# A change to a kernel

A Trainium2 kernel in raw Bass. Each change is traced through the code before it is run; then its result is given, and at the end why.

## The inputs

From the reference program:

~~~python
D_MODEL = 1024
BATCH = 1
SEQ = 512
DEPTH = 2
DEC_BATCH = 8
DEC_SEQ = 16
PAST_LEN = 1024
CHUNK = 64
N_HEADS = 16
HEAD_DIM = D_MODEL // N_HEADS
SB_BLOCK = 128
POOL_WINDOWS = (2, 4, 8, 16)
N_POOL_GROUPS = len(POOL_WINDOWS)
POOL_GROUP = D_MODEL // N_POOL_GROUPS
POOL_MAX = max(POOL_WINDOWS)
D_FF = ((8 * D_MODEL // 3 + 255) // 256) * 256
PLE_DIM = 256
N_POOL = (DEPTH + 1) // 2
N_SB = DEPTH // 2
ALPHA = (2.0 * DEPTH) ** 0.25
BETA = (8.0 * DEPTH) ** -0.25
LN_EPS = 1e-5
SB_SCALE = 1.0 / math.sqrt(HEAD_DIM)
kernel_name = "streaming_pool_stickbreak_hybrid"
_drawn_inputs = setup_inputs
def setup_inputs(seed: int = 0) -> dict:
    key = jax.random.key(seed)
    ks = jax.random.split(key, 20)
    nrm = jax.random.normal
    f32 = jnp.float32
    return {
        "x_prompt": nrm(ks[0], (BATCH, SEQ, D_MODEL), f32),
        "x_sample": nrm(ks[1], (DEC_BATCH, DEC_SEQ, D_MODEL), f32),
        "cache_k": nrm(ks[2], (N_SB, DEC_BATCH, PAST_LEN, N_HEADS, HEAD_DIM), f32),
        "cache_v": nrm(ks[3], (N_SB, DEC_BATCH, PAST_LEN, N_HEADS, HEAD_DIM), f32),
        "state_pool": nrm(ks[4], (N_POOL, DEC_BATCH, POOL_MAX - 1, D_MODEL), f32),
        "p_prompt": nrm(ks[5], (DEPTH, BATCH, SEQ, PLE_DIM), f32),
        "p_sample": nrm(ks[6], (DEPTH, DEC_BATCH, DEC_SEQ, PLE_DIM), f32),
        "ln_g": 1.0 + 0.02 * nrm(ks[7], (DEPTH, 4, D_MODEL), f32),
        "ln_b": 0.02 * nrm(ks[8], (DEPTH, 4, D_MODEL), f32),
        "ffn_w1": nrm(ks[9], (DEPTH, 2, D_MODEL, D_FF), f32) * D_MODEL ** -0.5,
        "ffn_w3": nrm(ks[10], (DEPTH, 2, D_MODEL, D_FF), f32) * D_MODEL ** -0.5,
        "ffn_w2": nrm(ks[11], (DEPTH, 2, D_FF, D_MODEL), f32) * (D_FF ** -0.5 * BETA),
        "pool_w": nrm(ks[12], (N_POOL, N_POOL_GROUPS, POOL_GROUP, POOL_GROUP), f32) * (POOL_GROUP ** -0.5 * BETA),
        "pool_scale": 1.0 + 0.02 * nrm(ks[13], (N_POOL, D_MODEL), f32),
        "sb_w_in": nrm(ks[14], (N_SB, D_MODEL, 3 * D_MODEL), f32) * D_MODEL ** -0.5,
        "sb_w_out": nrm(ks[15], (N_SB, D_MODEL, D_MODEL), f32) * (D_MODEL ** -0.5 * BETA),
        "ple_w_gate": nrm(ks[16], (DEPTH, D_MODEL, D_MODEL), f32) * D_MODEL ** -0.5,
        "ple_b_gate": 0.02 * nrm(ks[17], (DEPTH, D_MODEL), f32),
        "ple_w_proj": nrm(ks[18], (DEPTH, PLE_DIM, D_MODEL), f32) * (PLE_DIM ** -0.5 * BETA),
    }
def setup_inputs(seed=0):
    import zlib
    import numpy as np
    out = dict(_drawn_inputs(seed))
    spreads = {}
    factors = {'pool_scale': 23.673, 'ple_b_gate': 27.28}
    for name, (base, spread) in spreads.items():
        noise = np.random.default_rng([zlib.crc32(name.encode()), seed]).standard_normal(out[name].shape)
        drawn = base * np.exp(spread * noise) if base else spread * noise
        out[name] = __import__('jax').numpy.asarray(drawn.astype(out[name].dtype))
    for name, factor in factors.items():
        out[name] = (out[name] * factor).astype(out[name].dtype)
    return out
~~~

## The kernel

This version passes the check below. Parts that the changes do not touch are left out, as marked.

~~~python
from contextlib import ExitStack
import concourse.bass as bass
from concourse import mybir
P = 128
D_MODEL = 1024
SEQ = 512
DEPTH = 2
DEC_BATCH = 8
DEC_SEQ = 16
PAST = 1024
HEADS = 16
HEAD_DIM = D_MODEL // HEADS
WINDOWS = (2, 4, 8, 16)
PREV = max(WINDOWS) - 1
# ... lines 15 to 20 left out
TOKENS = SEQ + DEC_BATCH * DEC_SEQ
TILES = TOKENS // P
PROMPT_TILES = SEQ // P
HALF = TOKENS // 2
# ... lines 25 to 27 left out
PAIRS = HEADS // 2
SLOT = 12
EXT = PREV + SEQ + DEC_BATCH * (PREV + DEC_SEQ)
SEG = PREV + DEC_SEQ
KEY_BLOCKS = PAST // P
F32 = mybir.dt.float32
F32R = mybir.dt.float32r
I32 = mybir.dt.int32
# ... lines 36 to 49 stand in the diff
        self.n, self.half, self.pairs, self.then = n, half, pairs, then
        self.base = {}
        self.landed = 0
        self.after = None
def plan_stages():
    stages = []
    def add(kind, chunks=(0, 0), **more):
# ... lines 57 to 62 left out
    for layer in range(DEPTH):
        pool = layer % 2 == 0
        last = layer == DEPTH - 1
# ... lines 66 to 85 left out
        after = [s for s in stages[stages.index(st) + 1:] if s.chunks[0]]
        st.after = after[0].chunks if after else None
# ... lines 88 to 118 left out
def streaming_trunk(nc, x_prompt, x_sample, cache_k, cache_v, state_pool, p_prompt, p_sample, ln_g, ln_b, ffn_w1,
# ... lines 120 to 125 left out
    with ExitStack() as ctx:
        def sb(name, shape, dt=F32):
            return ctx.enter_context(nc.sbuf_tensor(name, shape, dt))
        def sem(name):
            return ctx.enter_context(nc.semaphore(name))
# ... lines 131 to 133 left out
        w_hi = sb("w_hi", [P, 2, SLOT, P], F32R)
        w_lo = sb("w_lo", [P, 2, SLOT, P], F32R)
        act = sb("act", [P, TOKENS])
        ident = sb("ident", [P, P])
        ident_r = sb("ident_r", [P, P], F32R)
        neg_tri = sb("neg_tri", [P, P])
        neg_ones = sb("neg_ones", [P, P])
        mask_f = sb("mask_f", [P, 2, P])
# ... lines 142 to 148 stand in the diff
        rstd = sb("rstd", [P, TILES])
        gate_b = sb("gate_b", [P, DEPTH, DC])
# ... lines 151 to 157 stand in the diff
        def place(where, name, shape, dt=F32, at=None):
            nbytes = 4
            for n in shape[1:]:
                nbytes *= n
            start = used.get(where.name, 0) if at is None else at
            used[where.name] = start + nbytes
            assert used[where.name] <= sizes[where.name], (name, used[where.name], sizes[where.name])
            base = nc.lookup_mls(where.name).memorylocations[0].addr
            return nc.alloc_sbuf_tensor_at(name, shape, dt, offset=base + start)
# ... lines 167 to 170 left out
        win = [place(at_xt, f"win{n}", [P, EXT + 1]) for n in range(2)]
        g_b = place(at_gb, "g_b", [P, D_MODEL])
        b_b = place(at_gb, "b_b", [P, D_MODEL])
        q_t = place(at_gb, "q_t", [P, TOKENS], at=0)
        k_t = place(at_gb, "k_t", [P, TOKENS])
        k_tok = place(at_gb, "k_tok", [P, TILES, P])
        h_hi = place(at_arena, "h_hi", [P, FH, TOKENS], F32R)
        h_lo = place(at_arena, "h_lo", [P, FH, TOKENS], F32R)
# ... lines 179 to 194 stand in the diff
        const_step = sem("const_step")
        const_r = sem("const_r")
        x_loaded = sem("x_loaded")
# ... lines 198 to 231 left out
        k_loaded = [sem("k_loaded0"), sem("k_loaded1")]
        v_loaded = [sem("v_loaded0"), sem("v_loaded1")]
        aux_full = [sem("aux_full_a"), sem("aux_full_v")]
        aux_free = [sem("aux_free_a"), sem("aux_free_v")]
        q_blk_zero = sem("q_blk_zero")
        q_blk_done = sem("q_blk_done")
        z_full = sem("z_full")
# ... lines 239 to 245 stand in the diff
        ot_act = sem("ot_act")
        ot_dve = sem("ot_dve")
        kv_stored = sem("kv_stored")
# ... lines 249 to 252 left out
        def block_source(st, s, i):
# ... lines 254 to 269 left out
            col = bass.ds(i * P, P)
# ... lines 271 to 285 left out
        kc = cache_k[0].rearrange("b (k p) h d -> p b k (h d)", p=P)
        vc = cache_v[0].rearrange("b (k p) h d -> p b k (h d)", p=P)
        def attend_pool(pool, st):
            after(pool, evac_dve, st.base["evac_dve"])
            pool.memset(q_blk[:], 0.0).then_inc(q_blk_zero, 1)
            k_out = new_k_prompt[0, 0].rearrange("(t p) h d -> p t (h d)", p=P)
            v_out = new_v_prompt[0, 0].rearrange("(t p) h d -> p t (h d)", p=P)
            ks_out = new_k_sample[0].rearrange("b s h d -> (b s) (h d)")
# ... lines 294 to 318 stand in the diff
            b = st.base
            def mm(out, w, xx, start=False):
# ... lines 321 to 328 stand in the diff
                aux_wait(i, 1)
                for n, (s, chunks) in enumerate(parts):
                    for half in range(2):
                        ins = products(s, chunks, moving(xt_hi), moving(xt_lo), (6, 7), first=(n == 0),
                                       last=(n == len(parts) - 1), only=(half,))
                        if n == len(parts) - 1:
                            ins.then_inc(aux_full[half], 1)
            def project_q(i):
                uses[:] = [0, 0]
                pe.wait_ge(w_split, b["w"] + 2 * i + 1)
                project(i, [(0, [(c, c) for c in range(8)])])
            def project_v(i):
                pe.wait_ge(w_split, b["w"] + 2 * i + 2)
                project(i, [(0, [(8 + c, c) for c in range(4)]), (1, [(c, 4 + c) for c in range(4)])])
            def project_k(i):
# ... lines 344 to 350 stand in the diff
                ins.then_inc(aux_full[0], 1)
                aux_wait(i, 1)
                pe.transpose(ps[:, 7, 0:P], src[:, SEQ:], ident[:]).then_inc(aux_full[1], 1)
# ... lines 354 to 367 stand in the diff
                    z = ps[:, u % 4, :]
                    if UNITS[u][0] == "p":
                        _, h, part = UNITS[u]
                        rows = slice(HEAD_DIM * h, HEAD_DIM * (h + 1))
                        blocks = {0: [(3, 0, 0), (2, P, 0), (4, 3 * P, 1)], 1: [(1, 0, 0)], 2: [(0, 0, 0)]}[part]
                        first = True
                        for kb, at, mask in blocks:
                            stop = TOKENS if kb == 4 else SEQ
                            n = stop - kb * P
                            mm(z[:, at:at + n], k_t[rows, kb * P:(kb + 1) * P], q_t[rows, kb * P:stop], start=first)
                            ins = mm(z[:, at:at + P], ident_r[:], mask_r[:, mask, :])
                            first = False
                    else:
# ... lines 381 to 399 stand in the diff
                        ins = mm(z[:, 0:n], neg_tri[:], sp[:, at:at + n])
                        kb3, kb2, kb1 = sp[:, 0:P], sp[:, P:3 * P], sp[:, 512:896]
                        later = {0: [(2 * P, 3 * P, kb3)], 1: [(P, 3 * P, kb2), (2 * P, 3 * P, kb3)],
                                 2: [(P, 4 * P, kb1), (2 * P, 4 * P, kb2), (3 * P, 4 * P, kb3)]}[part]
                        for lo, hi, src in later:
# ... lines 405 to 419 stand in the diff
                    if UNITS[u][0] == "p":
                        _, h, part = UNITS[u]
                        rows = slice(HEAD_DIM * h, HEAD_DIM * (h + 1))
                        v = lambda kb: v_tok[:, kb, rows]
                        if part == 0:
                            mm(ps[rows, 4, 3 * P:4 * P], v(3), w[:, 0:P], start=True)
                            mm(ps[rows, 4, 2 * P:4 * P], v(2), w[:, P:3 * P])
                            ins = mm(ps[rows, 5, 0:P], v(4), w[:, 3 * P:4 * P], start=True)
                        elif part == 1:
                            ins = mm(ps[rows, 4, P:4 * P], v(1), w[:, 0:3 * P])
                        else:
                            ins = mm(ps[rows, 4, :], v(0), w)
# ... lines 432 to 459 stand in the diff
            project_q(0)
            project_v(0)
            project_k(0)
            to_tokens(0, v_t, 2)
            to_tokens(0, k_t, 3)
            pair_of_heads(0, False, False)
            with pe.Fori(1, PAIRS - 1) as i:
# ... lines 467 to 470 left out
        def _(sp):
            for t in range(PROMPT_TILES):
                sp.dma_start(x[:, t, :], xp[:, t, :]).then_inc(x_loaded, 16)
            sp.dma_start(x[:, PROMPT_TILES, :], xs).then_inc(x_loaded, 16)
            def load_blocks(st, i, wait=True):
                for s in range(2):
                    if wait:
                        sp.wait_ge(w_split, st.base["w"] + 2 * i + s - 1)
                    for c0, n, src in block_source(st, s, i):
                        sp.dma_start(w_raw[:, s, c0:c0 + n, :], src).then_inc(w_loaded[s], 16)
# ... lines 481 to 498 stand in the diff
                if st.kind != "attention":
                    if st.base["w"] == 0:
                        load_blocks(st, 0, wait=False)
                    with sp.Fori(1 if st.base["w"] == 0 else 0, iterations(st)) as i:
# ... lines 503 to 516 left out
        def _(pool):
# ... lines 518 to 526 left out
            def load_gb(st):
                for dst, src in ((g_b, ln_g), (b_b, ln_b)):
                    row = src[st.layer, st.n:st.n + 1, :]
                    pool.dma_start(dst[:, :], row.broadcast_to([P, D_MODEL])).then_inc(gb_loaded, 16)
# ... lines 531 to 535 left out
            load_gb(norms[0])
            load_p(0)
            pool.memset(ident[:], 0.0)
# ... lines 539 to 545 stand in the diff
            link(pool.affine_select(out=ident[:], in_=ident[:], compare_op=ALU.not_equal, fill=1.0, base=0,
                                    pattern=[[-1, P]], channel_multiplier=1))
            link(pool.affine_select(out=neg_tri[:], in_=neg_tri[:], compare_op=ALU.is_ge, fill=0.0, base=0,
                                    pattern=[[-1, P]], channel_multiplier=1))
            link(pool.affine_select(out=mask_f[:], in_=mask_f[:], compare_op=ALU.is_gt, fill=MASKED, base=0,
                                    pattern=[[0, 2], [1, P]], channel_multiplier=-1))
            own = mask_f[:, 1, :].rearrange("p (b s) -> p b s", s=DEC_SEQ)
# ... lines 553 to 555 left out
            for st in stages:
# ... lines 557 to 575 left out
                    after(pool, up_full, b["up_full"])
                    pool.dma_start(state_t[:, :], state_pool[0].rearrange("b r d -> (b r) d")).then_inc(state_loaded, 16)
                    pool.memset(ext[:, :, 0:PREV], 0.0).then_inc(ext_zero, 1)
# ... lines 579 to 585 stand in the diff
            pool.wait_ge(pool_stored, 16 * (1 + DEC_BATCH))
            pool.wait_ge(kv_stored, 64 * PAIRS)
            pool.wait_ge(y_stored, 32)
        @block.scalar
        def _(se):
            def cvt(st, n, s, landed_at):
                k = st.chunks[s]
                se.wait_ge(w_loaded[s], landed_at)
                se.activation(w_hi[:, s, 0:k, :], w_raw[:, s, 0:k, :], ACT.Copy).then_inc(w_hi_done, 1)
# ... lines 595 to 601 left out
            first = next(s for s in stages if s.chunks[0])
            for st in stages:
                b = st.base
                if st.kind == "norm":
                    for t in range(TILES + 1):
# ... lines 607 to 609 left out
                        if t >= 1 and st.then != "none":
# ... lines 611 to 614 left out
                            if st.then == "split":
                                se.activation(xt_hi[:, :, n * P:(n + 1) * P],
                                              tile.rearrange("p (c t) -> p c t", t=P), ACT.Copy).then_inc(x_hi_done, 1)
                            elif n < PROMPT_TILES:
                                se.activation(ext[:, :, PREV + n * P:PREV + (n + 1) * P],
                                              tile.rearrange("p (c t) -> p c t", t=P), ACT.Copy).then_inc(x_hi_done, 1)
                            else:
                                for q in range(2):
                                    cc = slice(4 * q, 4 * q + 4)
                                    own = ext[:, cc, PREV + SEQ:].rearrange("p c (b s) -> p c b s", s=SEG)
# ... lines 625 to 631 left out
                elif st.kind == "window":
                    se.wait_ge(state_full, 1)
                    for q in range(2):
                        own = ext[:, 4 * q:4 * q + 4, PREV + SEQ:].rearrange("p c (b s) -> p c b s", s=SEG)
# ... lines 636 to 638 left out
                    for c in range(DC):
                        se.wait_ge(d_done, b["d_done"] + c + 1)
                        se.activation(h_hi[:, c, 0:SEQ], ext[:, c, PREV:PREV + SEQ], ACT.Copy)
                        own = ext[:, c, PREV + SEQ:].rearrange("p (b s) -> p b s", s=SEG)
                        se.activation(h_hi[:, c, SEQ:].rearrange("p (b s) -> p b s", s=DEC_SEQ), own[:, :, PREV:],
                                      ACT.Copy).then_inc(d_hi_done, 1)
                elif st.kind == "ple":
                    for c in range(PLE // P):
                        se.wait_ge(pt_full, b["pt_full"] + c + 1)
                        se.activation(p_hi[:, c, :], ps[:, 4 + 2 * c:6 + 2 * c, :].rearrange("p b n -> p (b n)")[:, 0:TOKENS],
                                      ACT.Copy).then_inc(pt_hi_done, 1)
                elif st.kind == "pair":
                    def pair(i, last):
# ... lines 652 to 657 left out
                        dst = act[:, :].rearrange("p (t n) -> p t n", t=2)
                        if st.what == "ffn":
                            se.activation(dst, gate, ACT.Silu).then_inc(act_done, 1)
                        else:
                            se.activation(dst, gate, ACT.Sigmoid,
                                          bias=gate_b[:, st.layer, bass.ds(i, 1)]).then_inc(act_done, 1)
                        next_cvt(st, i, 0, last)
                        if st.what == "ffn":
                            se.wait_ge(prod_done, b["prod_done"] + i + 1)
                            se.activation(h_hi[:, bass.ds(i, 1), :], act[:, :].rearrange("p (a n) -> p a n", a=1),
                                          ACT.Copy).then_inc(h_hi_done, 1)
# ... lines 669 to 684 left out
                elif st.kind == "tile":
                    def tiles(i, last):
                        for s in range(2):
                            se.wait_ge(acc_full, b["acc_full"] + 2 * i + s + 1)
                            if st.half == 0:
                                src = ps[:, 4 + 2 * s:6 + 2 * s, 0:HALF]
                                dst = y_t[:, bass.ds(2 * i + s, 1), :].rearrange("p a (t n) -> p (a t) n", t=2)
                                if st.what == "pool":
                                    se.activation(dst, src, ACT.Copy, scale=scale_p[:, bass.ds(2 * i + s, 1)]).then_inc(evac_act, 1)
                                else:
                                    se.activation(dst, src, ACT.Copy, scale=0.5 if st.what == "down" else 1.0).then_inc(evac_act, 1)
                            next_cvt(st, i, s, last)
                    if st.what == "pool":
                        se.wait_ge(small_loaded, 32)
                    with se.Fori(0, DC // 2 - 1) as i:
                        tiles(i, False)
# ... lines 701 to 707 stand in the diff
                        se.activation(dst, src, ACT.Copy, scale=scale).then_inc(aux_free[0], 1)
                    def weights(i, u):
                        se.wait_ge(s_full, NU * i + u + 1)
# ... lines 711 to 717 stand in the diff
                                n = cols_of(u)
                                e = e_buf[:, u % 2, 0:n]
                                se.wait_ge(na_done, NU * i + u + 1)
                                se.activation(e, e, ACT.Exp).then_inc(el_done, 1)
                                se.wait_ge(el_done, 2 * (NU * i + u) + 1)
# ... lines 723 to 743 stand in the diff
                            aux(i + 1, 4, k_tok[:, 0:4, :], tiled=True)
                    se.preload_act_table_set("natural_log_exp_and_others")
                    aux(0, 0, q_t[:, 0:HALF], SCALE, HALF)
                    aux(0, 1, v_t[:, 0:HALF], 1.0, HALF)
                    aux(0, 2, k_t[:, 0:HALF], 1.0, HALF)
                    aux(0, 3, v_tok[:, 0:4, :], tiled=True)
                    aux(0, 4, k_tok[:, 0:4, :], tiled=True)
# ... lines 751 to 753 left out
                    se.wait_ge(ot_dve, PAIRS)
                    for c in range(DC):
                        se.activation(xt_hi[:, c, :], o_t[:, c, :], ACT.Copy).then_inc(x_hi_done, 1)
# ... lines 757 to 759 left out
        def _(ve):
# ... lines 761 to 765 left out
            def cvt(n, s, k):
                ve.wait_ge(w_hi_done, n + 1)
                ve.tensor_tensor(w_lo[:, s, 0:k, :], w_raw[:, s, 0:k, :], w_hi[:, s, 0:k, :].bitcast(F32),
                                 ALU.subtract).then_inc(w_split, 1)
# ... lines 770 to 774 left out
            first = next(s for s in stages if s.chunks[0])
# ... lines 776 to 778 left out
            for st in stages:
                b = st.base
                if st.kind == "norm":
# ... lines 782 to 792 left out
                    def normalise(t):
# ... lines 794 to 799 left out
                        ve.scalar_tensor_tensor(x[:, t, :], x[:, t, :], rstd[:, t:t + 1], b_b[:, :],
                                                ALU.mult, ALU.add).then_inc(x_norm, 1)
                    def low(t):
# ... lines 803 to 805 left out
                        ve.tensor_tensor(xt_lo[:, :, cols],
                                         ps[:, bank:bank + 2, :].rearrange("p b (c t) -> p (b c) t", t=P),
                                         xt_hi[:, :, cols].bitcast(F32), ALU.subtract).then_inc(x_lo_done, 1)
                    if st.what == "norm" and stages[stages.index(st) - 1].kind == "tile" and st.n == 1 and st.layer == 0:
                        ve.wait_ge(pool_stored, 16 * (1 + DEC_BATCH))
# ... lines 811 to 820 left out
                elif st.kind == "window":
# ... lines 822 to 824 left out
                    def window(c):
# ... lines 826 to 837 left out
                        ve.scalar_tensor_tensor(ext[:, c, PREV:], src[:, PREV:EXT], 1.0 / w, ext[:, c, PREV:],
                                                ALU.mult, ALU.subtract).then_inc(d_done, 1)
                    def low(c):
# ... lines 841 to 843 left out
                        own = ext[:, c, PREV + SEQ:].rearrange("p (b s) -> p b s", s=SEG)
                        ve.tensor_tensor(h_lo[:, c, SEQ:].rearrange("p (b s) -> p b s", s=DEC_SEQ), own[:, :, PREV:],
                                         h_hi[:, c, SEQ:].bitcast(F32).rearrange("p (b s) -> p b s", s=DEC_SEQ),
                                         ALU.subtract).then_inc(d_lo_done, 1)
# ... lines 848 to 852 left out
                elif st.kind == "ple":
                    for c in range(PLE // P):
                        ve.wait_ge(pt_hi_done, b["pt_hi"] + c + 1)
                        ve.tensor_tensor(p_lo[:, c, :], ps[:, 4 + 2 * c:6 + 2 * c, :].rearrange("p b n -> p (b n)")[:, 0:TOKENS],
                                         p_hi[:, c, :].bitcast(F32), ALU.subtract).then_inc(pt_lo_done, 1)
                elif st.kind == "pair":
                    def pair(i, last):
# ... lines 860 to 864 left out
                        if st.what == "ffn":
                            ve.tensor_tensor(gate, gate, up, ALU.mult).then_inc(prod_done, 1)
                            ve.wait_ge(h_hi_done, b["h_hi"] + i + 1)
                            ve.tensor_tensor(h_lo[:, bass.ds(i, 1), :], act[:, :].rearrange("p (a n) -> p a n", a=1),
                                             h_hi[:, bass.ds(i, 1), :].bitcast(F32), ALU.subtract).then_inc(h_lo_done, 1)
# ... lines 870 to 876 left out
                elif st.kind == "tile":
                    def tiles(i, last):
                        for s in range(2):
                            if st.half == 1:
                                ve.wait_ge(acc_full, b["acc_full"] + 2 * i + s + 1)
                                dst = y_t[:, bass.ds(2 * i + s, 1), :].rearrange("p a (t n) -> p (a t) n", t=2)
                                ve.scalar_tensor_tensor(dst, ps[:, 4 + 2 * s:6 + 2 * s, 0:HALF], 0.5, dst,
                                                        ALU.mult, ALU.add).then_inc(evac_dve, 1)
                            next_cvt(st, i, s, last)
                    if st.half == 1:
                        after(ve, evac_act, b["evac_act"])
                    with ve.Fori(0, DC // 2 - 1) as i:
                        tiles(i, False)
# ... lines 890 to 896 stand in the diff
                        if scale:
                            ve.tensor_scalar(dst, src, scale, None, ALU.mult).then_inc(aux_free[1], 1)
                        else:
# ... lines 900 to 906 stand in the diff
                                           q_t[rows, SEQ:].rearrange("p (b s) -> p b s", s=DEC_SEQ)).then_inc(q_blk_done, 1)
                    def evac_tokens(i):
                        aux(i, 3, v_tok[:, 4, :], None, P)
                        aux(i, 4, k_tok[:, 4, :], None, P)
                    def pair_of_heads(i, last):
                        def neg_abs(u):
                            n = cols_of(u)
                            ve.wait_ge(z_full, NU * i + u + 1)
                            if u >= 2:
# ... lines 916 to 943 stand in the diff
                            evac_q(i + 1)
# ... lines 945 to 950 stand in the diff
                            past = ps[rows, 5, P:P + 2 * P].rearrange("p (b h s) -> p b h s", h=2, s=DEC_SEQ)[:, :, h, :]
                            ins = ve.tensor_tensor(dst, dst, past, ALU.add)
                        ins.then_inc(ot_dve, 1)
                        ve.wait_ge(kv_stored, 64 * i + 64)
                        if not last:
# ... lines 956 to 964 left out
                    for c in range(DC):
                        ve.wait_ge(x_hi_done, b["x_hi"] + c + 1)
                        ve.tensor_tensor(xt_lo[:, c, :], o_t[:, c, :], xt_hi[:, c, :].bitcast(F32),
                                         ALU.subtract).then_inc(x_lo_done, 1)
# ... lines 969 to 971 left out
        def _(pe):
# ... lines 973 to 986 left out
            for st in stages:
# ... lines 988 to 1034 left out
                elif st.kind == "pair":
# ... lines 1036 to 1038 left out
                    def pair(i, begun):
# ... lines 1040 to 1046 left out
                        own = (xt_hi, xt_lo) if st.what == "ffn" else (p_hi, p_lo)
                        products(1, same(st.chunks[1]), moving(own[0]), moving(own[1]), (2, 3)).then_inc(up_full, 1)
# ... lines 1049 to 1105 left out
~~~

## The check

Each version is built for the chip and then run in the instruction-level simulator with its race detector on. The run must end, and the outputs must be finite and agree with the reference within bounds. A version can fail by a data race, a semaphore race, a deadlock, NaN or inf, wrong values, a read of memory that it has not written, or a refusal by the build. The simulator fills memory that was never written with NaN and refuses most reads of bytes that still belong to an earlier tile.

## Change 1, to the kernel above

~~~diff
--- before.py
+++ after.py
@@ -36,14 +36,17 @@
 SIGN = -(1 << 31)
 ALU = mybir.AluOpType
 ACT = mybir.ActivationFunctionType
-UNITS = [("p", 0, 0), ("p", 1, 0), ("s", 0), ("p", 0, 1), ("s", 1), ("p", 1, 1), ("s", 2), ("p", 0, 2), ("s", 3),
-         ("p", 1, 2)]
+UNITS = [("p", 0, 0), ("p", 1, 0), ("p", 0, 1), ("s", 0), ("p", 1, 1), ("s", 1), ("p", 0, 2), ("s", 2), ("p", 1, 2),
+         ("s", 3)]
 NU = len(UNITS)
 SAMPLE_AT = [u for u, unit in enumerate(UNITS) if unit[0] == "s"]
 PART_AT = (0, 512, 896)
 PART_COLS = (512, 384, 512)
-AUX = 13
-RSTEPS = KEY_BLOCKS + 1
+SB = 4
+AUX = (13, 14)
+TOTALS_USE = 7
+def keys_uses(which, su):
+    return 5 + 2 * (su + 1) + (1 if which == 1 and su else 0)
 class Stage:
     def __init__(self, kind, chunks=(0, 0), what="", layer=0, n=0, half=0, pairs=0, then=""):
         self.kind, self.chunks, self.what, self.layer = kind, chunks, what, layer
@@ -142,7 +145,7 @@
         mask_r = sb("mask_r", [P, 2, P], F32R)
         rcp = sb("rcp", [P, PREV])
         eps = sb("eps", [P, 1])
-        zero = sb("zero", [P, 2, DEC_SEQ])
+        one = sb("one", [P, 1])
         stats = sb("stats", [P, TILES, 12])
         mv = sb("mv", [P, TILES, 2])
         std = sb("std", [P, TILES])
@@ -151,7 +154,7 @@
         scale_p = sb("scale_p", [P, DC])
         at_xt = ctx.enter_context(nc.sbuf_tensor("region_xt", [P, 2 * DC * TOKENS], F32))
         at_gb = ctx.enter_context(nc.sbuf_tensor("region_gb", [P, 2 * D_MODEL], F32))
-        arena_bytes = 76288
+        arena_bytes = 76320
         at_arena = ctx.enter_context(nc.sbuf_tensor("region_arena", [P, arena_bytes // 4], F32))
         sizes = {at_xt.name: 8 * DC * TOKENS, at_gb.name: 8 * D_MODEL, at_arena.name: arena_bytes}
         used = {}
@@ -179,16 +182,19 @@
         p_tok = place(at_arena, "p_tok", [P, TILES, PLE])
         p_hi = place(at_arena, "p_hi", [P, PLE // P, TOKENS], F32R)
         p_lo = place(at_arena, "p_lo", [P, PLE // P, TOKENS], F32R)
-        k_raw = place(at_arena, "k_raw", [P, 2, 2, KEY_BLOCKS, P], at=0)
-        v_raw = place(at_arena, "v_raw", [P, 2, 2, KEY_BLOCKS, P])
-        kc_t = place(at_arena, "kc_t", [P, 2, KEY_BLOCKS, P])
+        k_raw = place(at_arena, "k_raw", [P, 2, SB, SB, P], at=0)
+        v_raw = place(at_arena, "v_raw", [P, 2, SB, SB, P])
+        kc_t = place(at_arena, "kc_t", [P, SB, SB, P])
         sp_p = place(at_arena, "sp_p", [P, 2, sum(PART_COLS)])
-        sp_s = place(at_arena, "sp_s", [P, 2, 2, KEY_BLOCKS, 2, DEC_SEQ])
-        r_sum = place(at_arena, "r_sum", [P, 2, 2, KEY_BLOCKS, 2, DEC_SEQ])
+        relu_s = place(at_arena, "relu_s", [P, 2, 512])
+        s_sum = place(at_arena, "s_sum", [P, 2, 512])
+        total = place(at_arena, "total", [P, 8])
         e_buf = place(at_arena, "e_buf", [P, 2, 512])
         wt = place(at_arena, "wt", [P, 3, 512])
         q_blk = place(at_arena, "q_blk", [P, DEC_BATCH, 2, DEC_SEQ])
         v_tok = place(at_arena, "v_tok", [P, TILES, P])
+        own_sp = place(at_arena, "own_sp", [P, DEC_BATCH, 2, DEC_SEQ])
+        o_past = place(at_arena, "o_past", [P, 2, P])
         v_t = act
         o_t = y_t
         ps = ctx.enter_context(nc.psum_tensor("ps", [P, 8, 512], F32))
@@ -239,7 +245,12 @@
         na_done = sem("na_done")
         el_done = sem("el_done")
         sp_done = sem("sp_done")
-        r_step = sem("r_step")
+        own_copied = sem("own_copied")
+        relu_done = sem("relu_done")
+        arg_done = sem("arg_done")
+        w_rows_done = sem("w_rows_done")
+        past_saved = sem("past_saved")
+        past_full = sem("past_full")
         s_full = sem("s_full")
         wt_done = sem("wt_done")
         pv_done = sem("pv_done")
@@ -294,25 +305,12 @@
             vs_out = new_v_sample[0].rearrange("b s h d -> (b s) (h d)")
             with pool.Fori(0, PAIRS) as i:
                 col = bass.ds(i * P, P)
-                pool.wait_ge(aux_free[0], AUX * i + 5)
-                pool.wait_ge(aux_free[1], AUX * i + 5)
+                pool.wait_ge(aux_free[0], AUX[0] * i + 5)
+                pool.wait_ge(aux_free[1], AUX[1] * i + 5)
                 pool.dma_start(k_out[:, :, col], k_tok[:, 0:PROMPT_TILES, :]).then_inc(kv_stored, 16)
                 pool.dma_start(ks_out[:, col], k_tok[:, PROMPT_TILES, :]).then_inc(kv_stored, 16)
                 pool.dma_start(v_out[:, :, col], v_tok[:, 0:PROMPT_TILES, :]).then_inc(kv_stored, 16)
                 pool.dma_start(vs_out[:, col], v_tok[:, PROMPT_TILES, :]).then_inc(kv_stored, 16)
-                for su in range(4):
-                    slot = su % 2
-                    at = i * 4 * RSTEPS + su * RSTEPS
-                    pool.wait_ge(sp_done, NU * i + SAMPLE_AT[su] + 1)
-                    for h in range(2):
-                        own = sp_p[:, h, 384 + 2 * su * DEC_SEQ:384 + 2 * (su + 1) * DEC_SEQ]
-                        pool.tensor_tensor(r_sum[:, slot, :, KEY_BLOCKS - 1, h, :],
-                                           own.rearrange("p (b s) -> p b s", s=DEC_SEQ), zero[:, :, :],
-                                           ALU.add).then_inc(r_step, 1)
-                    for n, kb in enumerate(range(KEY_BLOCKS - 2, -1, -1)):
-                        pool.wait_ge(r_step, at + 2 + n)
-                        pool.tensor_tensor(r_sum[:, slot, :, kb], r_sum[:, slot, :, kb + 1],
-                                           sp_s[:, slot, :, kb + 1], ALU.add).then_inc(r_step, 1)
         def cols_of(u):
             return PART_COLS[UNITS[u][2]] if UNITS[u][0] == "p" else 512
         def attend(pe, st, products, moving):
@@ -321,8 +319,8 @@
                 return pe.matmul(out, w, xx, start=start, stop=True, skip_group_check=True)
             uses = [0, 0]
             def aux_wait(i, which):
-                if not isinstance(i, int) or AUX * i + uses[which]:
-                    pe.wait_ge(aux_free[which], AUX * i + uses[which])
+                if not isinstance(i, int) or AUX[which] * i + uses[which]:
+                    pe.wait_ge(aux_free[which], AUX[which] * i + uses[which])
                 uses[which] += 1
             def project(i, parts):
                 aux_wait(i, 0)
@@ -344,7 +342,7 @@
                 project(i, [(1, [(4 + c, c) for c in range(8)])])
             def to_tokens(i, src, evacuated):
                 for which in range(2):
-                    pe.wait_ge(aux_free[which], AUX * i + evacuated)
+                    pe.wait_ge(aux_free[which], AUX[which] * i + evacuated)
                 aux_wait(i, 0)
                 for t in range(PROMPT_TILES):
                     ins = pe.transpose(ps[:, 6, t * P:(t + 1) * P], src[:, t * P:(t + 1) * P], ident[:])
@@ -354,14 +352,21 @@
             def pair_of_heads(i, begun, last):
                 def cached_keys(su):
                     slot = su % 2
-                    pe.wait_ge(k_loaded[slot], 64 * i + 32 * (su // 2) + 32)
-                    for b2 in range(2):
-                        for which in range(2):
-                            aux_wait(i, which)
-                            for j in range(4):
-                                ins = pe.transpose(ps[:, 6 + which, j * P:(j + 1) * P],
-                                                   k_raw[:, slot, b2, 4 * which + j, :], ident[:])
-                            ins.then_inc(aux_full[which], 1)
+                    pe.wait_ge(k_loaded[slot], 128 * i + 64 * (su // 2) + 64)
+                    for j in range(SB):
+                        which = j % 2
+                        aux_wait(i, which)
+                        for kb in range(SB):
+                            ins = pe.transpose(ps[:, 6 + which, kb * P:(kb + 1) * P], k_raw[:, slot, j, kb, :], ident[:])
+                        ins.then_inc(aux_full[which], 1)
+                def own_totals():
+                    pe.wait_ge(own_copied, 2 * i + 2)
+                    aux_wait(i, 1)
+                    for b8 in range(DEC_BATCH):
+                        g, j = divmod(b8, SB)
+                        ins = mm(ps[32 * j:32 * (j + 1), 7, g:g + 1],
+                                 own_sp[:, b8].rearrange("p h s -> p (h s)"), one[:, 0:1], start=True)
+                    ins.then_inc(aux_full[1], 1)
                 def scores(u):
                     if u >= 4:
                         pe.wait_ge(wt_done, NU * i + u - 3)
@@ -381,19 +386,16 @@
                         su = UNITS[u][1]
                         pe.wait_ge(q_blk_done, 2 * i + 2)
                         for which in range(2):
-                            pe.wait_ge(aux_free[which], AUX * i + 5 + 2 * su + 2)
-                        first = True
-                        for b2 in range(2):
-                            for kb in range(KEY_BLOCKS):
-                                at = (b2 * KEY_BLOCKS + kb) * 2 * DEC_SEQ
-                                ins = mm(z[:, at:at + 2 * DEC_SEQ], kc_t[:, b2, kb, :],
-                                         q_blk[:, 2 * su + b2].rearrange("p h s -> p (h s)"), start=first)
-                                first = False
+                            pe.wait_ge(aux_free[which], AUX[which] * i + keys_uses(which, su))
+                        for j in range(SB):
+                            ins = mm(ps[32 * j:32 * (j + 1), u % 4, :],
+                                     q_blk[:, SB * (su // 2) + j].rearrange("p h s -> p (h s)"),
+                                     kc_t[:, j].rearrange("p k n -> p (k n)"), start=True)
                     ins.then_inc(z_full, 1)
                 def suffix(u):
-                    pe.wait_ge(sp_done, NU * i + u + 1)
                     z = ps[:, u % 4, :]
                     if UNITS[u][0] == "p":
+                        pe.wait_ge(sp_done, NU * i + u + 1)
                         _, h, part = UNITS[u]
                         sp = sp_p[:, h, :]
                         at, n = PART_AT[part], PART_COLS[part]
@@ -405,15 +407,15 @@
                             ins = mm(z[:, lo:hi], neg_ones[:], src)
                     else:
                         su = UNITS[u][1]
-                        mm(z, neg_tri[:], sp_s[:, su % 2].rearrange("p b k h s -> p (b k h s)"))
-                        pe.wait_ge(r_step, i * 4 * RSTEPS + (su + 1) * RSTEPS)
-                        ins = mm(z, neg_ones[:], r_sum[:, su % 2].rearrange("p b k h s -> p (b k h s)"))
+                        pe.wait_ge(w_rows_done, 4 * i + su + 1)
+                        for kb in range(SB):
+                            ins = pe.transpose(z[:, kb * P:(kb + 1) * P], relu_s[:, su % 2, kb * P:(kb + 1) * P], ident[:])
                     ins.then_inc(s_full, 1)
                 def values(u):
                     pe.wait_ge(wt_done, NU * i + u + 1)
                     if u == 0:
                         for which in range(2):
-                            pe.wait_ge(aux_free[which], AUX * i + 4)
+                            pe.wait_ge(aux_free[which], AUX[which] * i + 4)
                         if begun:
                             pe.wait_ge(ot_dve, i)
                     w = wt[:, u % 3, :]
@@ -432,28 +434,34 @@
                     else:
                         su = UNITS[u][1]
                         slot = su % 2
-                        pe.wait_ge(v_loaded[slot], 64 * i + 32 * (su // 2) + 32)
-                        for b2 in range(2):
-                            out = ps[:, 5, P + (2 * su + b2) * 2 * DEC_SEQ:P + (2 * su + b2 + 1) * 2 * DEC_SEQ]
-                            for kb in range(KEY_BLOCKS):
-                                at = (b2 * KEY_BLOCKS + kb) * 2 * DEC_SEQ
-                                ins = mm(out, v_raw[:, slot, b2, kb, :], w[:, at:at + 2 * DEC_SEQ])
+                        pe.wait_ge(v_loaded[slot], 128 * i + 64 * (su // 2) + 64)
+                        at = (1 + su // 2) * P
+                        for kb in range(SB):
+                            for j in range(SB):
+                                ins = mm(ps[32 * j:32 * (j + 1), 5, at:at + P], w[:, kb * P + 32 * j:kb * P + 32 * (j + 1)],
+                                         v_raw[:, slot, j, kb, :])
                     ins.then_inc(pv_done, 1)
-                fill = {NU - 1: project_q, NU: project_v, NU + 1: project_k}
+                fill = {NU - 1: project_q, NU + 1: project_v, NU + 3: project_k}
                 for u in range(NU + 4):
                     if u < NU:
                         if u == 0:
                             for which in range(2):
-                                pe.wait_ge(aux_free[which], AUX * i + 3)
+                                pe.wait_ge(aux_free[which], AUX[which] * i + 3)
                         scores(u)
                     if u + 1 in SAMPLE_AT:
                         cached_keys(SAMPLE_AT.index(u + 1))
+                    if u == 3:
+                        own_totals()
                     if 2 <= u < NU + 2:
                         suffix(u - 2)
                     if u >= 4:
                         values(u - 4)
                     if u in fill and not last:
                         fill[u](i + 1)
+                pe.wait_ge(past_saved, i + 1)
+                for g in range(2):
+                    ins = pe.transpose(ps[:, 5, (1 + g) * P:(2 + g) * P], o_past[:, g, :], ident[:])
+                ins.then_inc(past_full, 1)
                 if not last:
                     to_tokens(i + 1, v_t, 2)
                     to_tokens(i + 1, k_t, 3)
@@ -481,18 +489,19 @@
             def load_cache(i, su):
                 col = bass.ds(i * P, P)
                 slot = su % 2
+                blocks = slice(SB, 2 * SB) if su % 2 == 0 else slice(0, SB)
                 if su >= 2:
-                    sp.wait_ge(aux_full[1], AUX * i + 5 + 2 * (su - 1))
+                    sp.wait_ge(aux_full[1], AUX[1] * i + keys_uses(1, su - 2))
                 elif not isinstance(i, int) or i:
-                    sp.wait_ge(aux_full[1], AUX * i - AUX + 5 + 2 * (su + 3))
-                for b in range(2):
-                    sp.dma_start(k_raw[:, slot, b], kc[:, 2 * su + b, :, col]).then_inc(k_loaded[slot], 16)
+                    sp.wait_ge(aux_full[1], AUX[1] * i - AUX[1] + keys_uses(1, su + 2))
+                for j in range(SB):
+                    sp.dma_start(k_raw[:, slot, j], kc[:, SB * (su // 2) + j, blocks, col]).then_inc(k_loaded[slot], 16)
                 if su >= 2:
                     sp.wait_ge(pv_done, NU * i + SAMPLE_AT[su - 2] + 1)
                 elif not isinstance(i, int) or i:
                     sp.wait_ge(pv_done, NU * i - NU + SAMPLE_AT[su + 2] + 1)
-                for b in range(2):
-                    sp.dma_start(v_raw[:, slot, b], vc[:, 2 * su + b, :, col]).then_inc(v_loaded[slot], 16)
+                for j in range(SB):
+                    sp.dma_start(v_raw[:, slot, j], vc[:, SB * (su // 2) + j, blocks, col]).then_inc(v_loaded[slot], 16)
             for st in stages:
                 if not st.chunks[0]:
                     continue
@@ -539,7 +548,7 @@
             pool.memset(neg_tri[:], -1.0)
             pool.memset(neg_ones[:], -1.0)
             pool.memset(eps[:], EPS)
-            pool.memset(zero[:], 0.0)
+            pool.memset(one[:], 1.0)
             for t in range(PREV):
                 pool.memset(rcp[:, t:t + 1], 1.0 / (t + 1))
             link(pool.memset(mask_f[:], 0.0))
@@ -579,7 +588,6 @@
                 if st.kind == "attention":
                     attend_pool(pool, st)
                     pool.wait_ge(kv_stored, 64 * PAIRS)
-                    pool.wait_ge(r_step, 4 * RSTEPS * PAIRS)
                     pool.wait_ge(ot_dve, PAIRS)
                     load_gb(norms[norm_index])
                     load_p(1)
@@ -701,7 +709,7 @@
                     tiles(DC // 2 - 1, True)
                 elif st.kind == "attention":
                     def aux(i, m, dst, scale=1.0, cols=512, tiled=False):
-                        se.wait_ge(aux_full[0], AUX * i + m + 1)
+                        se.wait_ge(aux_full[0], AUX[0] * i + m + 1)
                         src = ps[:, 6, 0:cols]
                         if tiled:
                             src = src.rearrange("p (t n) -> p t n", n=P)
@@ -711,7 +719,8 @@
                         if u >= 3:
                             se.wait_ge(pv_done, NU * i + u - 2)
                         n = cols_of(u)
-                        se.activation(wt[:, u % 3, 0:n], ps[:, u % 4, 0:n], ACT.Exp).then_inc(wt_done, 1)
+                        func = ACT.Exp if UNITS[u][0] == "p" else ACT.Copy
+                        se.activation(wt[:, u % 3, 0:n], ps[:, u % 4, 0:n], func).then_inc(wt_done, 1)
                     def pair_of_heads(i, last):
                         for u in range(NU + 2):
                             if u < NU:
@@ -723,21 +732,27 @@
                                 se.activation(e, e, ACT.Ln, bias=1.0).then_inc(el_done, 1)
                             if u + 1 in SAMPLE_AT:
                                 su = SAMPLE_AT.index(u + 1)
-                                for b2 in range(2):
-                                    aux(i, 5 + 2 * su + b2, kc_t[:, b2, 0:4, :], tiled=True)
+                                for j in (0, 2):
+                                    aux(i, 5 + 2 * su + j // 2, kc_t[:, j], tiled=True)
+                            if u - 1 in SAMPLE_AT:
+                                su = SAMPLE_AT.index(u - 1)
+                                se.wait_ge(arg_done, 4 * i + su + 1)
+                                se.activation(relu_s[:, su % 2, :], relu_s[:, su % 2, :], ACT.Exp).then_inc(w_rows_done, 1)
                             if u >= 2:
                                 weights(i, u - 2)
                             if u in (2, 4) and not last:
                                 next_cvt(st, i, u // 2 - 1, last)
                             if u == NU - 1 and not last:
                                 aux(i + 1, 0, q_t[:, 0:HALF], SCALE, HALF)
-                            if u == NU and not last:
-                                aux(i + 1, 1, v_t[:, 0:HALF], 1.0, HALF)
                         if not last:
-                            aux(i + 1, 2, k_t[:, 0:HALF], 1.0, HALF)
+                            aux(i + 1, 1, v_t[:, 0:HALF], 1.0, HALF)
                         se.wait_ge(pv_done, NU * i + NU)
                         se.activation(o_t[:, bass.ds(i, 1), 0:SEQ], ps[:, 4:5, :], ACT.Copy)
                         se.activation(o_t[:, bass.ds(i, 1), SEQ:], ps[:, 5:6, 0:P], ACT.Copy).then_inc(ot_act, 1)
+                        se.activation(o_past[:, :, :], ps[:, 5, P:3 * P].rearrange("p (g n) -> p g n", g=2),
+                                      ACT.Copy).then_inc(past_saved, 1)
+                        if not last:
+                            aux(i + 1, 2, k_t[:, 0:HALF], 1.0, HALF)
                         se.wait_ge(kv_stored, 64 * i + 64)
                         if not last:
                             aux(i + 1, 3, v_tok[:, 0:4, :], tiled=True)
@@ -890,7 +905,7 @@
                     tiles(DC // 2 - 1, True)
                 elif st.kind == "attention":
                     def aux(i, m, dst, scale=None, cols=512, tiled=False):
-                        ve.wait_ge(aux_full[1], AUX * i + m + 1)
+                        ve.wait_ge(aux_full[1], AUX[1] * i + m + 1)
                         src = ps[:, 7, 0:cols]
                         if tiled:
                             src = src.rearrange("p (t n) -> p t n", n=P)
@@ -900,7 +915,7 @@
                             ve.tensor_copy(dst, src).then_inc(aux_free[1], 1)
                     def evac_q(i):
                         aux(i, 0, q_t[:, HALF:], SCALE, HALF)
-                        ve.wait_ge(aux_free[1], AUX * i + 1)
+                        ve.wait_ge(aux_free[1], AUX[1] * i + 1)
                         for h in range(2):
                             rows = slice(HEAD_DIM * h, HEAD_DIM * (h + 1))
                             ve.tensor_copy(q_blk[rows, :, h, :],
@@ -916,28 +931,54 @@
                                 ve.wait_ge(sp_done, NU * i + u - 1)
                             ve.tensor_scalar(e_buf[:, u % 2, 0:n].bitcast(I32), ps[:, u % 4, 0:n].bitcast(I32), SIGN, None,
                                              ALU.bitwise_or).then_inc(na_done, 1)
+                            if UNITS[u][0] == "s":
+                                su = UNITS[u][1]
+                                if su >= 2:
+                                    ve.wait_ge(s_full, NU * i + SAMPLE_AT[su - 2] + 1)
+                                ve.tensor_scalar(relu_s[:, su % 2, :], ps[:, u % 4, :], 0.0, None,
+                                                 ALU.max).then_inc(relu_done, 1)
                         def softplus(u):
                             n = cols_of(u)
                             ve.wait_ge(el_done, 2 * (NU * i + u) + 2)
-                            if UNITS[u][0] == "p":
-                                at = PART_AT[UNITS[u][2]]
-                                dst = sp_p[:, UNITS[u][1], at:at + n]
-                            else:
-                                su = UNITS[u][1]
-                                if su >= 2:
-                                    ve.wait_ge(s_full, NU * i + SAMPLE_AT[su - 2] + 1)
-                                dst = sp_s[:, su % 2].rearrange("p b k h s -> p (b k h s)")
+                            at = PART_AT[UNITS[u][2]]
+                            dst = sp_p[:, UNITS[u][1], at:at + n]
                             ve.scalar_tensor_tensor(dst, ps[:, u % 4, 0:n], 0.0, e_buf[:, u % 2, 0:n],
                                                     ALU.max, ALU.add).then_inc(sp_done, 1)
+                            if u == 1:
+                                ve.wait_ge(sp_done, NU * i + 2)
+                                for h in range(2):
+                                    ve.tensor_copy(own_sp[:, :, h, :],
+                                                   sp_p[:, h, 3 * P:4 * P].rearrange("p (b s) -> p b s", s=DEC_SEQ)
+                                                   ).then_inc(own_copied, 1)
+                        def suffix(u):
+                            su = UNITS[u][1]
+                            slot = su % 2
+                            ve.wait_ge(el_done, 2 * (NU * i + u) + 2)
+                            ve.wait_ge(relu_done, 4 * i + su + 1)
+                            if su == 0:
+                                ve.wait_ge(aux_free[1], AUX[1] * i + TOTALS_USE + 1)
+                            else:
+                                ve.wait_ge(arg_done, 4 * i + su)
+                            start = s_sum[:, 0, 0:1] if slot else total[:, su // 2:su // 2 + 1]
+                            ve.tensor_tensor_scan(s_sum[:, slot, ::-1], e_buf[:, u % 2, ::-1], relu_s[:, slot, ::-1], start,
+                                                  ALU.add, ALU.add).then_inc(sp_done, 1)
+                            ve.wait_ge(sp_done, NU * i + u + 1)
+                            ve.tensor_tensor(relu_s[:, slot, :], ps[:, u % 4, :], s_sum[:, slot, :],
+                                             ALU.subtract).then_inc(arg_done, 1)
                         neg_abs(0)
                         for u in range(NU):
                             if u + 1 in SAMPLE_AT:
                                 su = SAMPLE_AT.index(u + 1)
-                                for b2 in range(2):
-                                    aux(i, 5 + 2 * su + b2, kc_t[:, b2, 4:8, :], tiled=True)
+                                for j in (1, 3):
+                                    aux(i, keys_uses(1, su) - 2 + j // 2, kc_t[:, j], tiled=True)
+                            if u == 3:
+                                aux(i, TOTALS_USE, total[:, 0:2], None, 2)
                             if u + 1 < NU:
                                 neg_abs(u + 1)
-                            softplus(u)
+                            if UNITS[u][0] == "p":
+                                softplus(u)
+                            else:
+                                suffix(u)
                             if u in (2, 4) and not last:
                                 next_cvt(st, i, u // 2 - 1, last)
                         if not last:
@@ -945,6 +986,7 @@
                             aux(i + 1, 1, v_t[:, HALF:], None, HALF)
                             aux(i + 1, 2, k_t[:, HALF:], None, HALF)
                         ve.wait_ge(ot_act, i + 1)
+                        ve.wait_ge(past_full, i + 1)
                         for h in range(2):
                             rows = slice(HEAD_DIM * h, HEAD_DIM * (h + 1))
                             dst = o_t[rows, bass.ds(i, 1), SEQ:].rearrange("p a (b s) -> p (a b) s", s=DEC_SEQ)
~~~

### Trace

1. Hunks in order.
- UNITS reordered, SAMPLE_AT = [3, 5, 7, 9]; AUX = (13, 14); TOTALS_USE = 7; `keys_uses`.
- `zero` becomes `one`; arena 76320 bytes.
- `k_raw`, `v_raw`, `kc_t` reshaped; new `relu_s`, `s_sum`, `total`, `own_sp`, `o_past`.
- Six semaphores replace `r_step`; Pool's `r_sum` chain goes, with its `sp_done` and `r_step` waits.
- PE: `cached_keys` and `own_totals` (banks 6, 7), sample scores, transposes in bank u%4, values into bank 5, new `fill`, `o_past` transposes into bank 5.
- SP: four DMAs per cache load.
- ACT: Copy for sample weights, Exp on `relu_s`, the `o_past` copy, moved `aux`.
- DVE: relu, `own_sp` copies, scan, `past_full` wait.

2. Does the arena fit? k_raw 16384 + v_raw 16384 + kc_t 8192 + sp_p 11264 = 52224. Adding relu_s 4096, s_sum 4096, total 32 gives 60448. Adding e_buf 4096, wt 6144, q_blk 1024, v_tok 2560, own_sp 1024, o_past 1024 gives 76320, equal to `arena_bytes`. Growth is 32 bytes.

3. Do the aux counts agree? Bank 6: 5 + 4×2 = 13 uses. Bank 7 adds `own_totals`: 14. PE order on bank 7: uses 0–4, `cached_keys(0)` at u=2 takes 5 and 6, `own_totals` at u=3 takes 7, later keys take 8–9, 10–11, 12–13. `keys_uses(1, su)` = 7, 10, 12, 14, so DVE's m runs 5–6, 8–9, 10–11, 12–13, with 7 at u==3. ACT's m runs 5–12, and `keys_uses(0, su)` = 7, 9, 11, 13. All match. SP waits for `aux_full[1]` at 7 (su=2) and 10 (su=3), and 14i−2 and 14i across pairs. Each follows the last transpose (j=3) of that slot. `k_loaded`: 64 per load, two loads per slot per pair, matching `128 * i + 64 * (su // 2) + 64`.

4. Deadlock in the pair? `own_totals` waits for `own_copied` ≥ 2i+2, from DVE softplus(1), which needs only scores(2) and ACT's Ln(1). PE suffix(3) at step 5 waits for `w_rows_done` 4i+1. ACT raises it at its u=4, after aux for keys(1), which PE issued at step 4, and after `arg_done` from DVE suffix(3). That needs scores(4), issued at step 4. At the tail, ACT does aux(i+1,0) at u=9 (project_q, PE step 9) and aux(i+1,1) after its loop (project_v, step 11). PE step 13 runs values(9), then project_k, whose bank-6 wait is met by aux(i+1,1). `past_saved` follows `pv_done` NU·i+10. No cycle forms.

5. `kc_t` reuse. ACT rewrites `kc_t[:, 0]` at u=4 after `aux_full[0]` from keys(1), which PE issues after scores(3), the reader. Matmuls complete in program order (the Trainium skill, "TensorE: Matmul & The Clock Gate"), so the read is over.

6. `total`. `own_totals` writes bank 7 columns 0 and 1, quadrant j, with b8 = 0..7 covering all 128 partitions. The second `start=True` clears bits, not data. DVE copies two columns, and the scan waits for `aux_free[1]` ≥ 14i+8, which that copy raises. Columns 2–7 are never read. `one` is set by the prologue memset; the wait that orders the constants is left out.

7. Scan ordering. For slot 1, `start = s_sum[:, 0, 0:1]` is the total of the later key blocks, covered by `arg_done` ≥ 4i+su. Even su loads blocks 4–7, odd su blocks 0–3. ACT's Exp on `relu_s` waits for `arg_done`. The relu rewrite for su ≥ 2 waits for `s_full`. For su < 2, `ot_act` of the previous pair follows `pv_done`, which is after the transposes. PE's transposes into z wait for `w_rows_done`, which follows the subtract that reads z. The Trainium skill does not say whether a scan accepts step −1. The operands all start at partition 0.

8. Values into bank 5. values(0) and values(1) with `start=True` on `ps[rows, 5, 0:P]` clear bits on all four quadrants. Columns 128–383 then overwrite first and accumulate over kb and the second su. Shapes: lhsT [128, 32], rhs [128, 128], out [32, 128]. After the transpose, columns read (g j h s), which matches `"p (b h s)"`.

9. The new ACT copy and `ot_act`. ACT issues the bank 4 copy, then the bank 5 copy `.then_inc(ot_act, 1)`, then the `o_past` copy of `ps[:, 5, P:3 * P]` `.then_inc(past_saved, 1)`. PE writes bank 5 only after `pe.wait_ge(past_saved, i + 1)`. The `ot_act` copy reads columns 0:128 of the same bank and carries no wait seen by PE. It stands earlier on ACT's queue, which is strict FIFO (the Trainium skill, "PSUM — Partial Sum Buffer"). The bytes are disjoint, and the later increment fires on completion. DVE reads bank 5 only after both `ot_act` and `past_full`. `o_past` is rewritten in the next pair after `pv_done`, which follows the transposes on PE. values(0) of the next pair waits for `ot_dve` ≥ i.

10. The changed position of project_v. `v_t = act` is written by ACT aux(i+1,1). Its reader, to_tokens(i), finished before the scores of pair i. `k_t` is rewritten after project_k at step 13, past all scores. `q_blk` and `q_t` are rewritten after project_q at step 9, which follows scores(9), now a sample unit reading `q_blk`. Program order on PE closes this.

11. `own_sp` and `sp_p` on DVE. The copy waits for `sp_done` ≥ NU·i+2. The next pair's softplus(0) rewrites `sp_p[:, 0, 0:512]` after `el_done`. Its chain runs through PE, which waited for `own_copied`. The rewrite of `own_sp` follows `past_full`, after `own_totals`. `total` is rewritten in pair i+1 after `aux_full[1]`, and PE had waited for `w_rows_done` 4i+4, after the scans. `s_sum[:, 0]` in the su=0 scan of pair i+1 is covered the same way.

12. `e_buf` and bank sharing. neg_abs(u) waits for `sp_done` NU·i+u−1, and the scan raises `sp_done` once per sample unit, keeping 10 per pair. ACT weights(u) reads bank u%4 after `s_full`. For prompt units this follows `sp_done`; for sample units it follows the subtract. scores(u+4) waits for `wt_done`. `wt_done`, `s_full` and `pv_done` each keep one incrementing engine, as do the six new semaphores.

13. Weighing. Counts, space, waits and layouts all close, and no certain fault appears in the printed lines. The reversed scan is an operand form the Trainium skill does not settle. The riskiest new access is PE's transpose of `o_past` into bank 5 between ACT's and DVE's reads, closed by `pe.wait_ge(past_saved, i + 1)` and `ve.wait_ge(past_full, i + 1)`. The forecast is a pass.

Verdict before the run: it passes the check (chance of passing: 62 in 100).

### Result

The version passed the check.

## Why change 1 passed

A near version failed with a data race:

~~~text
PsumBankConflict: PSUM bank conflict (core 0): PE WRITE(ps) and the earlier Activation READ(ps) both use PSUM bank 5, partitions 0-31, and nothing orders them: the earlier instruction is Activation instruction #508 and engine PE is only synchronized with Activation instructions through #506.
Prior Instruction I-1932 : ACT Activation out=[dt.float32@y_t_set:R[Activation_tmp_1930][[5120, 128], [1, 128]]] in=[dt.float32@ps_set+2560:[[4096, 128], [1, 128]], 0, 1, 0] func=ActivationFunctionType.Copy  update:S[ot_act]++1
[cut]
~~~

From that version to this one:

~~~diff
--- before.py
+++ after.py
@@ -748,8 +748,8 @@
                             aux(i + 1, 1, v_t[:, 0:HALF], 1.0, HALF)
                         se.wait_ge(pv_done, NU * i + NU)
+                        se.activation(o_t[:, bass.ds(i, 1), 0:SEQ], ps[:, 4:5, :], ACT.Copy)
+                        se.activation(o_t[:, bass.ds(i, 1), SEQ:], ps[:, 5:6, 0:P], ACT.Copy).then_inc(ot_act, 1)
                         se.activation(o_past[:, :, :], ps[:, 5, P:3 * P].rearrange("p (g n) -> p g n", g=2),
                                       ACT.Copy).then_inc(past_saved, 1)
-                        se.activation(o_t[:, bass.ds(i, 1), 0:SEQ], ps[:, 4:5, :], ACT.Copy)
-                        se.activation(o_t[:, bass.ds(i, 1), SEQ:], ps[:, 5:6, 0:P], ACT.Copy).then_inc(ot_act, 1)
                         if not last:
                             aux(i + 1, 2, k_t[:, 0:HALF], 1.0, HALF)
~~~

The tightest place is PSUM bank 5 at the end of a pair of heads. The change adds PE transposes of `o_past` into `ps[:, 5, (1 + g) * P:(2 + g) * P]`, guarded by one wait, `pe.wait_ge(past_saved, i + 1)`. ACT reads bank 5 twice: columns 0:128 for `o_t`, raising `ot_act`, and columns 128:384 for `o_past`, raising `past_saved`. Here the `o_past` copy is issued last, so the wait covers both reads.

In the near version the `o_past` copy stood first. PE was then synchronized through #506, while #508, two instructions later, was I-1932, the `ot_act` copy from `ps_set+2560` (5 × 512, bank 5). The text as cut does not name the PE instruction; it is likely the first `o_past` transpose. The columns are disjoint, yet the Trainium skill, "PSUM — Partial Sum Buffer", states that two engines on one bank and quadrant collide even at different addresses, which agrees with the message. That a wait covers earlier ACT instructions comes from the message and from that page's strict FIFO for ScalarE. The kernel before the change has the same two `o_t` copies, but there PE's next bank 5 write is values(0), behind `pe.wait_ge(ot_dve, i)`, which follows `ve.wait_ge(ot_act, i + 1)`.

The trace in hindsight. The forecast was right. Step 9 decided it: the `ot_act` copy precedes the `past_saved` copy on ACT. Its remark that the bytes are disjoint protects nothing. Step 4 is false in "needs only scores(2) and ACT's Ln(1)": DVE first runs neg_abs(0) to neg_abs(2), so scores(0), scores(1) and softplus(0) are needed too. Its "That needs scores(4)" is true but incomplete: DVE suffix(3) also waits for `aux_free[1]` ≥ 14i+8, from `own_totals` at PE step 3. Both are met before the waiting steps. Step 9 is one low in "values(0) of the next pair waits for `ot_dve` ≥ i": with i as the pair just ended, the next pair waits for i + 1. Step 6 rested on left-out lines for the ordering of `one`. The pass settles that the build and simulator accept the reversed scan; on the chip it is not run.

To carry over. When a change adds a TensorE write into a PSUM bank that another engine reads several times, check that PE's wait covers that engine's last read of the bank and quadrant, whatever the columns.
